# A change to a kernel

A Trainium2 kernel in raw Bass. Each change is traced through the code before it is run; then its result is given, and at the end why.

## The inputs

From the reference program:

~~~python
D_MODEL = 1024
BATCH = 1
SEQ = 512
DEPTH = 1
BLOCK = 128
WINDOW = 128
H_A = 8
KV_A = 2
G_A = H_A // KV_A
DH_A = 64
H_B = 4
DH_B = 64
N_BUCKETS = 32
MAX_EXACT = N_BUCKETS // 2
REL_MAX_DIST = 128
N_BIAS_HEADS = H_A + H_B
N_EXPERTS = 32
TOP_K = 4
D_FF = D_MODEL
SWIGLU_ALPHA = 1.702
SWIGLU_LIMIT = 7.0
MOE_BLOCK = 128
NORM_EPS = 1e-6
SUBLN_EPS = 1e-5
QA_W = H_A * DH_A
KA_W = KV_A * DH_A
VA_W = KV_A * DH_A
QB_W = H_B * 2 * DH_B
KB_W = H_B * 2 * DH_B
VB_W = H_B * 2 * DH_B
SPLIT_SIZES = (QA_W, KA_W, VA_W, QB_W, KB_W, VB_W, D_MODEL, D_MODEL)
IN_W = QA_W + KA_W + VA_W + QB_W + KB_W + VB_W + 2 * D_MODEL
MIX_W = QA_W + H_B * 2 * DH_B
kernel_name = "hybrid_swa_sink_diffattn_moe_block"
_drawn_inputs = setup_inputs
def setup_inputs(seed: int = 0) -> dict:
    key = jax.random.key(seed)
    ks = jax.random.split(key, 22)
    nrm = jax.random.normal
    f32 = jnp.float32
    L, D, E, F = DEPTH, D_MODEL, N_EXPERTS, D_FF
    return {
        "x": nrm(ks[0], (BATCH, SEQ, D), f32),
        "c": nrm(ks[1], (BATCH, D), f32),
        "rel_bias_table": 0.2 * nrm(ks[2], (N_BUCKETS, N_BIAS_HEADS), f32),
        "w_ada": 0.5 * D ** -0.5 * nrm(ks[3], (L, D, 6 * D), f32),
        "b_ada": 0.01 * nrm(ks[4], (L, 6 * D), f32),
        "g_mix_pre": 1.0 + 0.05 * nrm(ks[5], (L, D), f32),
        "g_mix_post": 1.0 + 0.05 * nrm(ks[6], (L, D), f32),
        "g_ffn_pre": 1.0 + 0.05 * nrm(ks[7], (L, D), f32),
        "g_ffn_post": 1.0 + 0.05 * nrm(ks[8], (L, D), f32),
        "w_in": D ** -0.5 * nrm(ks[9], (L, D, IN_W), f32),
        "w_out": MIX_W ** -0.5 * nrm(ks[10], (L, MIX_W, D), f32),
        "attn_sinks": nrm(ks[11], (L, H_A), f32),
        "diff_lambda": 0.1 * nrm(ks[12], (L, 4, DH_B), f32),
        "diff_subln_g": 1.0 + 0.05 * nrm(ks[13], (L, 2 * DH_B), f32),
        "w_router": D ** -0.5 * nrm(ks[14], (L, D, E), f32),
        "b_router": 0.01 * nrm(ks[15], (L, E), f32),
        "w_gate_up": D ** -0.5 * nrm(ks[16], (L, E, D, 2 * F), f32),
        "b_gate_up": 0.01 * nrm(ks[17], (L, E, 2 * F), f32),
        "w_down": F ** -0.5 * nrm(ks[18], (L, E, F, D), f32),
        "b_down": 0.01 * nrm(ks[19], (L, E, D), f32),
    }
def setup_inputs(seed=0):
    import zlib
    import numpy as np
    out = dict(_drawn_inputs(seed))
    spreads = {}
    factors = {'g_ffn_post': 4.284,
     'attn_sinks': 6.561,
     'b_router': 3.691,
     'b_gate_up': 8.0,
     'b_down': 8.0}
    for name, (base, spread) in spreads.items():
        noise = np.random.default_rng([zlib.crc32(name.encode()), seed]).standard_normal(out[name].shape)
        drawn = base * np.exp(spread * noise) if base else spread * noise
        out[name] = __import__('jax').numpy.asarray(drawn.astype(out[name].dtype))
    for name, factor in factors.items():
        out[name] = (out[name] * factor).astype(out[name].dtype)
    return out
~~~

## The kernel

This version passes the check below. Parts that the changes do not touch are left out, as marked.

~~~python
import math
from contextlib import ExitStack
import numpy as np
import concourse.bass as bass
from concourse import mybir
F32 = mybir.dt.float32
F32R = mybir.dt.float32r
BF16 = mybir.dt.bfloat16
I32 = mybir.dt.int32
U32 = mybir.dt.uint32
ALU = mybir.AluOpType
ACT = mybir.ActivationFunctionType
AX_X = mybir.AxisListType.X
P = 128
# ... lines 15 to 18 left out
H_A, KV_A, DH = 8, 2, 64
G_A = H_A // KV_A
H_B = 4
# ... lines 22 to 26 left out
EPS, EPS_SUB = 1e-6, 1e-5
LAM_INIT = 0.8 - 0.6 * math.exp(0.0)
QK_SCALE = DH ** -0.5
MASKED = -1e30
UN = 512
HK = KC // 2
NB = T // P
IN_FLIGHT, AHEAD = 4, 3
# ... lines 35 to 38 left out
C_QA, C_KA, C_QB = 0, H_A * DH, (H_A + 2 * KV_A) * DH
# ... lines 40 to 45 left out
def constants():
# ... lines 47 to 50 left out
    near = (dist >= 0) & (dist < P)
    causal = dist >= 0
    oh = np.zeros((N_BUCKETS + 1, 2, REL), np.float32)
    oh[:N_BUCKETS, 0], oh[N_BUCKETS, 0] = hot * near, ~near
# ... lines 55 to 72 left out
def program(nc, ctx, x, c, rel_bias_table, w_ada, b_ada, g_mix_pre, g_mix_post, g_ffn_pre, g_ffn_post, w_in, w_out,
# ... lines 74 to 77 left out
    def dram(name, shape, dt):
        return nc.dram_tensor(name, shape, dt, kind="Internal").ap()
    bias_d = dram("bias_vectors", (H_A + H_B, REL), F32)
    wide_d = dram("bias_vectors_repeated", (H_A + H_B, P, REL), F32)
# ... lines 82 to 86 left out
    KB = 1024
    def at(name, shape, dt, off):
        return nc.alloc_sbuf_tensor_at(name, shape, dt, offset=base + off)
# ... lines 90 to 97 left out
    otb = at("otb", [P, H_B, T], F32, 24 * KB)
    on = at("on", [P, H_B, P], F32, 32 * KB)
# ... lines 100 to 109 left out
    rawm = [at(f"rawm{s}", [P, 2, D], F32, 8 * s * KB) for s in range(HALVES)]
    wl = [at(f"wl{s}", [P, 2, D], F32R, 8 * s * KB) for s in range(HALVES)]
    wh = [at(f"wh{s}", [P, 2, D], F32R, (96 + 8 * s) * KB) for s in range(SPL)]
    sums = at("sums", [P, TC, D], F32, 32 * KB)
    x1e = at("x1e", [P, TC, D], F32, 48 * KB)
    yo = at("yo", [P, TC, D], F32, 64 * KB)
    junke = at("junke", [P, D], F32, 80 * KB)
    place = at("place", [P, T], F32, 189 * KB)
    tokens = at("tokens", [P, T], F32, 191 * KB)
    qk = at("qk", [P, 12, T], F32, 96 * KB)
    ka2 = at("ka2", [P, KV_A, T], F32, 120 * KB)
    nat = at("nat", [P, TC, 5 * UN], F32, 124 * KB)
    ht = at("ht", [P, KC, T], F32, 124 * KB)
    hx = at("hx", [P, 2, D], F32, 144 * KB)
    mrow = at("mrow", [1, 4, UN], F32, 96 * KB)
    bmods = at("bmods", [1, 4 * UN], F32, 106 * KB)
    gprec = at("gprec", [P, KC], F32, 104 * KB)
    gcol = at("gcol", [P, KC], F32, 104 * KB + 32)
    shcol = at("shcol", [P, KC], F32, 104 * KB + 64)
    xsq = at("xsq", [P, D], F32, 152 * KB)
    xs = at("xs", [P, TC, D], F32, 164 * KB)
    va = at("va", [P, TC, P], F32, 164 * KB)
    toep = at("toep", [P, H_A + H_B, 2 * P], F32, 166 * KB)
    rv = at("rv", [H_A, 2, REL], F32, 166 * KB)
    oh = at("oh", [N_BUCKETS + 1, 2 * REL], F32, 178 * KB)
    acc = at("acc", [P, 6, D], F32, 181 * KB)
    grow1 = at("grow1", [P, D], F32, 181 * KB)
    grow2 = at("grow2", [P, D], F32, 185 * KB)
    gpm = at("gpm", [P, D], F32, 189 * KB)
    shf = at("shf", [P, D], F32, 193 * KB)
    gf = at("gf", [P, D], F32, 197 * KB)
    gpf = at("gpf", [P, D], F32, 201 * KB)
    grow3 = at("grow3", [P, D], F32, 44 * KB)
    xh = at("xh", [P, KC, P], F32R, 128 * KB)
    xl = at("xl", [P, KC, P], F32R, 132 * KB)
    ah = at("ah", [P, KC, P], F32R, 136 * KB)
    al = at("al", [P, KC, P], F32R, 140 * KB)
    actv = at("actv", [P, D], F32, 144 * KB)
    upv = at("upv", [P, D], F32, 148 * KB)
    yb = at("yb", [P, D], F32, 152 * KB)
    xb = at("xb", [P, D], F32, 175 * KB)
    bparts = at("bparts", [96, 2 * D], BF16, 180 * KB)
    bdn = at("bdn", [E, D], F32, 184 * KB)
    hotT = at("hotT", [E, T], F32, 94 * KB)
    inits = at("inits", [P, TC, D], F32, 136 * KB)
    small_at = [205 * KB]
    def small(name, shape, dt):
        n = int(np.prod(shape[1:])) * (2 if dt == BF16 else 4)
        t = at(name, shape, dt, small_at[0])
        small_at[0] += -(-n // 32) * 32
        assert base + small_at[0] <= 229344
        return t
    ident = small("ident", [P, P], F32)
    stab = small("stab", [P, NB * (E + 2), 2], I32)
    stabf = stab[:].bitcast(F32)
    sel = small("sel", [96, E + 1], BF16)
    icur = small("icur", [P, 2], I32)
    tokf = small("tokf", [P, 1], F32)
    warm = small("warm", [P, 1], F32)
    ptab = small("ptab", [1, 2, MORE + 3], I32)
    ntab = small("ntab", [1, 1], I32)
    one = small("one", [P, 1], F32)
    nhalf = small("nhalf", [P, H_B], F32)
    cact = small("cact", [P, KC], F32)
    sinkb = small("sinkb", [P, H_A], F32)
    nsink = small("nsink", [P, H_A], F32)
    farb = small("farb", [P, H_B], F32)
    subg = small("subg", [P, 1], F32)
    subgs = small("subgs", [P, 1], F32)
    nlam0 = small("nlam0", [P, 1], F32)
    nlam = small("nlam", [P, 1], F32)
    tabx = small("tabx", [N_BUCKETS + 1, H_A + H_B], F32)
    rs = small("rs", [P, 3, TC], F32)
    rs1 = small("rs1", [P, 3, TC], F32)
    ccol = at("ccol", [P, KC], F32, 156 * KB)
    csig = at("csig", [P, KC], F32, 156 * KB + 32)
    lp = at("lp", [P, 4, DH], F32, 157 * KB)
    lprod = at("lprod", [P, 2, DH], F32, 158 * KB)
    lsum = at("lsum", [P, 2], F32, 159 * KB)
    lexp = at("lexp", [P, 2], F32, 159 * KB + 32)
# ... lines 190 to 195 stand in the diff
        t = at(name, shape, dt, r_at[0])
        r_at[0] += -(-n // 32) * 32
        assert r_at[0] <= 175 * KB
        return t
    lg = route("lg", [P, TC, E], F32)
    mv = route("mv", [P, TC, 8], F32)
    mi = route("mi", [P, TC, 8], U32)
    ef = route("ef", [P, TC, TOPK], F32)
    hot = route("hot", [P, TC, TOPK, E], F32)
    hotr = route("hotr", [P, TC, TOPK, E], F32)
    mask = route("mask", [P, TC, E], BF16)
    rsel = route("rsel", [P, TC * TOPK], F32)
    dest = route("dest", [P, TC * TOPK], I32)
    rows = route("rows", [P, TC * TOPK, 2], I32)
    rowsf = rows[:].bitcast(F32)
    hotw = route("hotw", [P, TC, E], F32)
    experts = route("experts", [P, E], F32)
    brow = route("brow", [P, E], F32)
    upperf = route("upperf", [P, P], F32)
    upper = route("upper", [P, P], BF16)
    onesb = route("onesb", [P, P], BF16)
    pick = route("pick", [E, 2 * (E + 2)], F32)
    over = route("over", [E, 4], F32)
    wexp = route("wexp", [P, TC, TOPK], F32)
    wsum = route("wsum", [P, 2, TC], F32)
    self_ = route("self", [96, E + 1], F32)
    past = at("past", [1, MORE + 1, E], F32, 160 * KB)
    pastm = at("pastm", [1, MORE + 1, E], F32, 162 * KB)
    plan = at("plan", [1, 4, MORE + 1], F32, 164 * KB)
    nkf = at("nkf", [1, 2 * (E + 2)], F32, 165 * KB)
    ps = ctx.enter_context(nc.psum_tensor("ps", [P, 8, UN], F32))
    def sem(name):
        return ctx.enter_context(nc.semaphore(name))
    bmods_in = sem("bmods_in")
    c_in, x_in, gpre_in, small_in, bada_in = map(sem, ("c_in", "x_in", "gpre_in", "small_in", "bada_in"))
    oh_in, biasv_out, wide_out, toep_in, wo_in, ball_in, grow_in = map(
        sem, ("oh_in", "biasv_out", "wide_out", "toep_in", "wo_in", "ball_in", "grow_in"))
    raw_in = [sem(f"raw_in{s}") for s in range(4)]
    pool_set, one_set, csig_ready, cact_ready, ada_step, raw_used = map(
        sem, ("pool_set", "one_set", "csig_ready", "cact_ready", "ada_step", "raw_used"))
    lam_step, lexp_ready = sem("lam_step"), sem("lexp_ready")
    mrow_ready, col_ps, col_ready, ht_copied = map(sem, ("mrow_ready", "col_ps", "col_ready", "ht_copied"))
    xss_ready, xrs_step, hx_ready, h_ready, ht_ps, hh_ready, hl_ready = map(
        sem, ("xss_ready", "xrs_step", "hx_ready", "h_ready", "ht_ps", "hh_ready", "hl_ready"))
    wh_ready, half0_used, acc_done, evac_done = map(sem, ("wh_ready", "half0_used", "acc_done", "evac_done"))
    rv_ps, rv_ready, tab_ready = sem("rv_ps"), sem("rv_ready"), sem("tab_ready")
    latemod_ps, latemod_ready, shf_ready = sem("latemod_ps"), sem("latemod_ready"), sem("shf_ready")
# ... lines 243 to 248 stand in the diff
        sem, ("sig_gates", "ya_ps", "yb_ps", "y1_ready", "y2_ready", "y_ready", "yss_ready", "yrs_step", "yg_ready",
              "x1_ready"))
    x1ss_ready, x1rs_step, h2x_ready, h2_ready, h2t_ps, h2t_ready, lg_ps, lg_ready = map(
        sem, ("x1ss_ready", "x1rs_step", "h2x_ready", "h2_ready", "h2t_ps", "h2t_ready", "lg_ps", "lg_ready"))
    x1_out, h2_out = [sem("x1_out0"), sem("x1_out1")], [sem("h2_out0"), sem("h2_out1")]
    xr_in = [sem("xr_in0"), sem("xr_in1")]
    route_in, slot_init, route_step, rank_ps, dest_ready, slot_out, slot_in = map(
        sem, ("route_in", "slot_init", "route_step", "rank_ps", "dest_ready", "slot_out", "slot_in"))
    over_ready, nk_ps, nk_ready, wdiff_ready, wexp_ready = map(
        sem, ("over_ready", "nk_ps", "nk_ready", "wdiff_ready", "wexp_ready"))
    y_out, plan_step, plan_ready = map(sem, ("y_out", "plan_step", "plan_ready"))
    junk_step, top_step, dest_step, wsum_step = map(sem, ("junk_step", "top_step", "dest_step", "wsum_step"))
    bias_step = sem("bias_step")
    weight_ready, hotw_ready, hotT_ps, hotT_ready, init_ps, init_ready, sum_init, stab_init, bdn_in, spare_init = map(
        sem, ("weight_ready", "hotw_ready", "hotT_ps", "hotT_ready", "init_ps", "init_ready", "sum_init", "stab_init",
              "bdn_in", "spare_init"))
    hotw_step = sem("hotw_step")
    def halves(ap):
        return ap.rearrange("p (a b) -> p a b", a=2)
    def flat(ap):
        return ap.rearrange("p a b -> p (a b)")
    UNITS = [u for n in range(TC) for u in [("A", n, g) for g in range(KV_A)] + [("B", n, h) for h in range(H_B)]]
    N_T, N_N = 3, 5
    N_W = N_T + N_N
    N_BIAS = 7
    N_SMALL = 9
    def win_half(col, h, n=UN):
        return w_in[0, h * HK * P:(h + 1) * HK * P, col].rearrange("(k p) n -> p k n", p=P)
    def bcast(src, n):
# ... lines 278 to 291 stand in the diff
        return (max(u[1] - 1, 0) if u[0] == "A" else 0), u[1] + 1
    def scores_ps(i):
        w = 2 * (i % 2)
        if UNITS[i][0] == "A":
            lo = P if UNITS[i][1] == 0 else 0
            return ps[:, w:w + 2, :].rearrange("p a (b k) -> p (a b) k", b=2)[:, :, lo:2 * P]
        return ps[:, w:w + 2, :]
    def scores_sb(i):
        if UNITS[i][0] == "A":
            lo = P if UNITS[i][1] == 0 else 0
            return s_sb[i % IN_FLIGHT][:].rearrange("p (a k) -> p a k", a=4)[:, :, lo:2 * P]
        return s_sb[i % IN_FLIGHT][:].rearrange("p (m k) -> p m k", m=2)[:, :, 0:keys(UNITS[i])[1] * P]
    def attention_pe(pe):
        def scores(i):
# ... lines 306 to 312 stand in the diff
                    a, b = place // 2, place % 2
                    lo = (place % 2) * 2 * P + (P if n == 0 else 0)
                    ins = nc.tensor.matmul(ps[:, w + a, lo:lo + (k1 - k0) * P],
                                           qk[64 * a:64 * a + 64, 2 * g + b, n * P:(n + 1) * P],
                                           ka2[64 * a:64 * a + 64, g, k0 * P:k1 * P], start=True, stop=True)
            else:
                for m in range(2):
                    ins = nc.tensor.matmul(ps[:, w + m, 0:(n + 1) * P], qk[64 * m:64 * m + 64, 4 + g, n * P:(n + 1) * P],
                                           qk[64 * m:64 * m + 64, 8 + g, 0:(n + 1) * P], start=True, stop=True)
            ins.then_inc(s_ps, 1)
        def transposed(i):
            kind, n, g = UNITS[i]
            pe.wait_ge(p_ready, i + 1)
            if i == 0:
                pe.wait_ge(latemod_ready, 2)
            if i:
                pe.wait_ge(pt_ready, i)
            if kind == "A":
                for place in range(4):
                    for j in range(1 if n == 0 else 0, 2):
                        ins = nc.tensor.transpose(ps[:, 4 + place // 2, (place % 2 * 2 + j) * P:(place % 2 * 2 + j + 1) * P],
                                                  s_sb[i % IN_FLIGHT][:, (2 * place + j) * P:(2 * place + j + 1) * P], ident[:])
            else:
                for j in range(n + 1):
                    ins = nc.tensor.transpose(ps[:, 4, j * P:(j + 1) * P], s_sb[i % IN_FLIGHT][:, j * P:(j + 1) * P], ident[:])
            ins.then_inc(t_ps, 1)
        def values(i):
            kind, n, g = UNITS[i]
            pe.wait_ge(pt_ready, i + 1)
            if i == 0:
                pe.wait_ge(latemod_ready, 3)
            if kind == "A":
                if n_a(i) > 1:
                    pe.wait_ge(o_ready, n_a(i) - 1)
                if n >= 2 and g == 0:
                    pe.wait_ge(ot_ready, n - 1)
                js = range(1 if n == 0 else 0, 2)
                for place in range(4):
                    a, b = place // 2, place % 2
                    for j in js:
                        ins = nc.tensor.matmul(ps[64 * a:64 * a + 64, 6, b * P:(b + 1) * P],
                                               va[:, n - 1 + j, 64 * g:64 * g + 64],
                                               pt[:, i % 2, (2 * place + j) * P:(2 * place + j + 1) * P],
                                               start=(j == js[0]), stop=(j == 1))
            else:
                if n and g == 0:
                    pe.wait_ge(on_ready, n)
                for j in range(n + 1):
                    ins = nc.tensor.matmul(ps[:, 7, g * P:(g + 1) * P], pt[:, i % 2, j * P:(j + 1) * P],
                                           nat[:, j, g * P:(g + 1) * P], start=(j == 0), stop=(j == n))
            ins.then_inc(o_ps, 1)
        def outputs_transposed(n):
            pe.wait_ge(on_ready, n + 1)
            pe.wait_ge(o_ready, min(2 * n + 4, 2 * TC))
            for h in range(H_B):
                ins = nc.tensor.transpose(ps[:, 6, h * P:(h + 1) * P], on[:, h, :], ident[:])
            ins.then_inc(ot_ps, 1)
        for i in range(AHEAD):
            scores(i)
        for i in range(len(UNITS)):
            transposed(i)
            if i + AHEAD < len(UNITS):
                scores(i + AHEAD)
            values(i)
            if i >= 2 and UNITS[i - 2][0] == "B" and UNITS[i - 2][2] == H_B - 1:
                outputs_transposed(UNITS[i - 2][1])
        outputs_transposed(TC - 1)
    def attention_dve(dve):
        dve.wait_ge(toep_in, 16 * 5)
        def before(i):
            kind, n, g = UNITS[i]
            w = i % IN_FLIGHT
            if i >= IN_FLIGHT:
                dve.wait_ge(t_ps, i - IN_FLIGHT + 1)
            dve.wait_ge(s_ps, i + 1)
            src, dst = scores_ps(i), scores_sb(i)
            if kind == "A":
# ... lines 390 to 396 stand in the diff
                                               ALU.mult, ALU.min).then_inc(mx_step, 1)
                dve.wait_ge(mx_step, total(n_max, i) - 1)
                nc.vector.tensor_tensor(st[:, w, DSK, :], st[:, w, NMX, :], sinkb[:, 4 * g:4 * g + 4],
                                        ALU.add).then_inc(mx_step, 1)
                return
            near = max(n - 1, 0) * P
            width = (n + 1) * P - near
# ... lines 404 to 413 stand in the diff
        def after(i):
            kind, n, g = UNITS[i]
            w = i % IN_FLIGHT
            dst = scores_sb(i)
            width = dst.shape[2]
            dve.wait_ge(exp_ready, total(n_exp, i))
            if kind == "A":
                nc.vector.tensor_tensor(st[:, w, DEN, :], st[:, w, SUM, :], st[:, w, ESK, :], ALU.add).then_inc(den_step, 1)
                dve.wait_ge(den_step, total(n_den, i) - 1)
                nc.vector.reciprocal(st[:, w, FAC, :], st[:, w, DEN, :]).then_inc(den_step, 1)
                dve.wait_ge(den_step, total(n_den, i))
# ... lines 425 to 434 stand in the diff
        def bias_parts(n):
            if n == 0:
                dve.wait_ge(ball_in, 16 * 3)
                dve.wait_ge(latemod_ready, 3)
                nc.vector.tensor_scalar(ball[:, D:2 * D], ball[:, D:2 * D], 1.0, None, ALU.add).then_inc(bias_step, 1)
                dve.wait_ge(bias_step, 1)
                nc.vector.tensor_copy(bparts[:], ball[:]).then_inc(bias_step, 1)
                return
            cut, lo = ((False, 1), (False, 2), (True, 1), (True, 2), (False, 2), (True, 2))[n - 1]
            rows = slice(32 * lo, 32 * lo + 32)
            dve.wait_ge(bias_step, n + 1)
            if cut:
                nc.vector.tensor_copy(bparts[rows, :], ball[rows, :]).then_inc(bias_step, 1)
# ... lines 448 to 457 stand in the diff
                                    sn[:, 2, :].unsqueeze(2).to_broadcast([P, H_B, P]), ALU.mult).then_inc(on_ready, 1)
        for i in range(AHEAD):
            before(i)
        dve.wait_ge(grow_in, 48)
        dve.wait_ge(latemod_ps, 4)
        nc.vector.tensor_tensor(halves(gpf[:]), ps[:, 6:8, :], halves(grow3[:]), ALU.mult).then_inc(latemod_ready, 1)
        after(0)
        for i in range(len(UNITS)):
            if i + 1 < len(UNITS):
                after(i + 1)
            if i + AHEAD < len(UNITS):
                before(i + AHEAD)
            if i and UNITS[i - 1][0] == "B" and UNITS[i - 1][2] == H_B - 1:
                sub_norm(UNITS[i - 1][1])
            if 8 <= i < 8 + N_BIAS:
                bias_parts(i - 8)
        sub_norm(TC - 1)
    def attention_act(act):
        def exps(i):
            kind, n, g = UNITS[i]
# ... lines 478 to 488 stand in the diff
            if i >= 2:
                act.wait_ge(o_ps, i - 1)
            if kind == "A":
                lo = P if n == 0 else 0
                src = ps[:, 4:6, :].rearrange("p a (b k) -> p (a b) k", b=2)[:, :, lo:2 * P]
                dst = pt[:, i % 2, :].rearrange("p (a k) -> p a k", a=4)[:, :, lo:2 * P]
# ... lines 495 to 500 stand in the diff
                                     ps[:, 6, 0:2 * P].rearrange("p (a q) -> p a q", a=2), ACT.Copy).then_inc(o_ready, 1)
            elif g == H_B - 1:
                for h in range(H_B):
                    if n or h:
                        act.wait_ge(osq_ready, H_B * n + h)
                    nc.scalar.activation(osq[:], ps[:, 7, h * P:(h + 1) * P], ACT.Square,
                                         accum_out=sn[:, 0, h:h + 1]).then_inc(osq_ready, 1)
        def outputs_transposed(n):
            act.wait_ge(ot_ps, n + 1)
            nc.scalar.activation(otb[:, :, n * P:(n + 1) * P], ps[:, 6, :].rearrange("p (h q) -> p h q", h=H_B),
                                 ACT.Identity, scale=subgs[:, 0:1]).then_inc(ot_ready, 1)
        for i in range(AHEAD):
            exps(i)
        for i in range(len(UNITS)):
            copies(i)
            if i + AHEAD < len(UNITS):
                exps(i + AHEAD)
            if i >= 2 and UNITS[i - 2][0] == "B" and UNITS[i - 2][2] == H_B - 1:
                outputs_transposed(UNITS[i - 2][1])
# ... lines 520 to 526 stand in the diff
            pe.wait_ge(o_ready, 2 * (t + 1))
            pe.wait_ge(ot_ready, t + 1)
            if t == 0:
                pe.wait_ge(p_ready, len(UNITS))
            for b, (src, free, done) in enumerate(((ota, y1_ready, ya_ps), (otb, y2_ready, yb_ps))):
                if t:
                    pe.wait_ge(free, t)
                for half in range(2):
                    for k in range(4):
                        ins = nc.tensor.matmul(ps[:, 2 * b + half, :], src[:, k, t * P:(t + 1) * P],
                                               wo[:, 4 * b + k, half * UN:(half + 1) * UN], start=(k == 0), stop=(k == 3))
                ins.then_inc(done, 1)
        def router(t):
            pe.wait_ge(h2_ready, t + 1)
            if t == 0:
                pe.wait_ge(pt_ready, len(UNITS))
                pe.wait_ge(ot_ready, TC)
                pe.wait_ge(route_in, 16 * N_ROUTE)
            else:
                pe.wait_ge(h2t_ready, t)
            for k in range(KC):
                ins = nc.tensor.transpose(ps[:, 4 + k // 4, (k % 4) * P:(k % 4 + 1) * P],
                                          h2s[:, t % 2, k * P:(k + 1) * P], ident[:])
            ins.then_inc(h2t_ps, 1)
            pe.wait_ge(h2t_ready, t + 1)
            if t:
                pe.wait_ge(lg_ready, t)
            for k in range(KC):
                ins = nc.tensor.matmul(ps[:, 6, 0:E], h2t[:, k, :], wr[:, k, :], start=(k == 0), stop=(k == KC - 1))
            ins.then_inc(lg_ps, 1)
        def ranks(t):
            pe.wait_ge(route_step, masks_done(t))
            if t:
                pe.wait_ge(dest_step, 2 * t - 1)
            for s in range(t + 1):
                ins = nc.tensor.matmul(ps[:, 7, t * E:(t + 1) * E], upper[:] if s == t else onesb[:],
                                       mask[:, s, :], start=(s == 0), stop=(s == t))
            ins.then_inc(rank_ps, 1)
        def hot_transposed(n):
            pe.wait_ge(hotw_ready, 2 * n + 2)
            pe.wait_ge(h2t_ready, TC - 1 + n)
            for t in range(2 * n, 2 * n + 2):
                ins = nc.tensor.transpose(ps[0:E, 4, t * P:(t + 1) * P], hotw[:, t, :], ident[:])
            ins.then_inc(hotT_ps, 1)
        def sums_begun(n):
            pe.wait_ge(hotT_ready, n + 1)
            if n == 0:
                pe.wait_ge(bdn_in, 16)
            for t in range(2 * n, 2 * n + 2):
                if n == 0:
                    pe.wait_ge((y1_ready, y2_ready)[t], TC)
                else:
                    pe.wait_ge(init_ready, t - 1)
                for half in range(2):
                    ins = nc.tensor.matmul(ps[:, 2 * (t % 2) + half, :], hotT[:, t * P:(t + 1) * P],
                                           bdn[:, half * UN:(half + 1) * UN], start=True, stop=True)
                ins.then_inc(init_ps, 1)
        branches(0)
        for t in range(TC):
            if t + 1 < TC:
                branches(t + 1)
            if t:
                ranks(t - 1)
            if t == TC - 1:
                hot_transposed(0)
                sums_begun(0)
            router(t)
        ranks(TC - 1)
        pe.wait_ge(lg_ready, TC)
        for t in range(TC):
            ins = nc.tensor.matmul(ps[0:E, 6, 0:1], mask[:, t, :], onesb[:, 0:1], start=(t == 0), stop=(t == TC - 1))
        ins.then_inc(rank_ps, 1)
        hot_transposed(1)
        pe.wait_ge(over_ready, 4)
        nc.tensor.matmul(ps[0:1, 5, 0:2 * (E + 2)], over[:, 3:4], pick[:], start=True, stop=True).then_inc(nk_ps, 1)
        sums_begun(1)
    def masks_done(t):
        return 3 + 3 * (t + 1)
    def merge_act(act):
        for t in range(TC):
            nc.scalar.activation(nat[:, t, UN:], nat[:, t, UN:], ACT.Sigmoid).then_inc(sig_gates, 1)
        n_junk = [0]
        def square(src, dst):
            if n_junk[0]:
                act.wait_ge(junk_step, n_junk[0])
            nc.scalar.activation(junk[:], src, ACT.Square, accum_out=dst).then_inc(junk_step, 1)
            n_junk[0] += 1
        for t in range(TC):
# ... lines 615 to 627 left out
            nc.scalar.activation(wexp[:, t, :], wexp[:, t, :], ACT.Exp, accum_out=wsum[:, 0, t:t + 1]).then_inc(wexp_ready, 1)
# ... lines 629 to 641 left out
    def merge_dve(dve):
        def chosen(t):
# ... lines 644 to 654 left out
            with nc.allow_low_precision(reason="sums of 0 and 1 that are 0 or 1"):
                nc.vector.tensor_reduce(mask[:, t, :], hot[:, t, :, :].rearrange("p j e -> p e j"), AX_X,
                                        ALU.add).then_inc(route_step, 1)
        def weighted(t):
            dve.wait_ge(wexp_ready, t + 1)
            nc.vector.reciprocal(wsum[:, 1, t:t + 1], wsum[:, 0, t:t + 1]).then_inc(wsum_step, 1)
# ... lines 661 to 663 left out
        def hot_weighted(t):
# ... lines 665 to 670 left out
            nc.vector.tensor_reduce(hotw[:, t, :], hotr[:, t, :, :].rearrange("p j e -> p e j"), AX_X,
                                    ALU.add).then_inc(hotw_ready, 1)
        def dests(t):
# ... lines 674 to 679 left out
            nc.vector.tensor_reduce(rsel[:, TOPK * t:TOPK * (t + 1)], hotr[:, t, :, :], AX_X, ALU.add).then_inc(dest_step, 1)
            dve.wait_ge(dest_step, 2 * t + 2)
            nc.vector.scalar_tensor_tensor(dest[:, TOPK * t:TOPK * (t + 1)], rsel[:, TOPK * t:TOPK * (t + 1)], float(E),
                                           ef[:, t, :], ALU.mult, ALU.add).then_inc(dest_ready, 1)
# ... lines 684 to 689 left out
        for t in range(TC):
# ... lines 691 to 700 left out
            nc.vector.tensor_tensor(y1[:, w, :], y1[:, w, :], y2[:, w, :], ALU.add).then_inc(y_ready, 1)
            dve.wait_ge(junk_step, 2 * t + 1)
            nc.vector.tensor_scalar(rs[:, 1, t:t + 1], rs[:, 0, t:t + 1], 1.0 / D, EPS, ALU.mult,
                                    ALU.add).then_inc(yrs_step, 1)
# ... lines 705 to 710 left out
            nc.vector.tensor_tensor(x1s[:, w, :], x1s[:, w, :], y2[:, w, :], ALU.add).then_inc(x1_ready, 1)
            dve.wait_ge(junk_step, 2 * t + 2)
            nc.vector.tensor_scalar(rs1[:, 1, t:t + 1], rs1[:, 0, t:t + 1], 1.0 / D, EPS, ALU.mult,
                                    ALU.add).then_inc(x1rs_step, 1)
# ... lines 715 to 722 left out
            nc.vector.tensor_tensor(h2s[:, w, :], y1[:, w, :], shf[:], ALU.add).then_inc(h2_ready, 1)
# ... lines 724 to 726 left out
            nc.vector.tensor_tensor(lg[:, t, :], ps[:, 6, 0:E], brow[:], ALU.add).then_inc(lg_ready, 1)
# ... lines 728 to 735 left out
        nc.vector.tensor_reduce(over[:, 3:4], over[:, 0:3], AX_X, ALU.add).then_inc(over_ready, 1)
        dve.wait_ge(nk_ps, 1)
        nc.vector.tensor_copy(nkf[:], ps[0:1, 5, 0:2 * (E + 2)]).then_inc(nk_ready, 1)
    def plan_dve(dve):
# ... lines 740 to 745 left out
        nc.vector.tensor_reduce(plan[:, 0, :], past[:], AX_X, ALU.add).then_inc(plan_step, 1)
# ... lines 747 to 749 left out
        nc.vector.tensor_reduce(plan[:, 1, :], pastm[:], AX_X, ALU.add).then_inc(plan_step, 1)
# ... lines 751 to 753 left out
        nc.vector.scalar_tensor_tensor(plan[:, 3, :], plan[:, 2, :], float(E + 2), plan[:, 0, :], ALU.mult,
                                       ALU.add).then_inc(plan_step, 1)
# ... lines 756 to 760 left out
        nc.vector.tensor_scalar(ptab[:, 1, 2:], plan[:, 3, :], float(E + 3), None, ALU.add).then_inc(plan_step, 1)
# ... lines 762 to 765 left out
    def merge_pool(pool, power):
        pool.wait_ge(pt_ready, len(UNITS))
# ... lines 768 to 788 left out
        for t in range(TC):
            power(rs[:, 2, t:t + 1], rs[:, 1, t:t + 1], yrs_step, 2 * t + 1)
            power(rs1[:, 2, t:t + 1], rs1[:, 1, t:t + 1], x1rs_step, 2 * t + 1)
# ... lines 792 to 797 left out
    def merge_sync(sp):
        sp.wait_ge(t_ps, len(UNITS))
# ... lines 800 to 815 left out
    half_used, wh_done, wl_done = map(sem, ("half_used", "wh_done", "wl_done"))
    rawm_in = raw_in + [sem(f"rawm_in{s}") for s in range(4, HALVES)]
    xg_in, xt_done, xh_done, xl_done, gcur, scur = map(sem, ("xg_in", "xt_done", "xh_done", "xl_done", "gcur", "scur"))
    g_ready, u_ready, act_ready, at_done, ah_done, al_done, y_copied = map(
        sem, ("g_ready", "u_ready", "act_ready", "at_done", "ah_done", "al_done", "y_copied"))
    passed, tokens_in, scur_last = sem("passed"), sem("tokens_in"), sem("scur_last")
    warmed = sem("warmed")
# ... lines 823 to 839 left out
    def load_half(sp, v, src):
        sp.dma_start(rawm[v][:], src).then_inc(rawm_in[v], 16)
# ... lines 842 to 894 left out
    def experts_pe(pe):
        def transposed(src, done):
            for k in range(KC):
                ins = nc.tensor.transpose(TURNED[:, k // 4, (k % 4) * P:(k % 4 + 1) * P], src[:, k * P:(k + 1) * P], ident[:])
# ... lines 899 to 957 left out
    def experts_act(act):
# ... lines 959 to 983 left out
        def outputs(p, halves_used, first=False):
# ... lines 985 to 988 left out
            nc.scalar.activation(yb[:], flat(DOWNED), ACT.Identity, scale=stabf[:, bass.ds(column, 1), 1]).then_inc(y_copied, 1)
# ... lines 990 to 1070 left out
    def experts_pool(pool):
# ... lines 1072 to 1086 left out
        def scatter(p, done=scur):
# ... lines 1088 to 1092 left out
            pool.indirect_dma_start(out=sum_d, out_offset=bass.IndirectOffsetOnAxis(ap=column(1, p, done, p - (E - 1) if done is scur else 1), axis=0),
                                    in_=yb[:], in_offset=None, bounds_check=T + P - 1, oob_is_err=True,
                                    compute_op=ALU.add).then_inc(y_out, 16)
# ... lines 1096 to 1114 left out
    tokf_ready, place_ready, last_ps, sums_in, x1e_in, fin_out = map(
        sem, ("tokf_ready", "place_ready", "last_ps", "sums_in", "x1e_in", "fin_out"))
    comb_step, fsq_ready, frs_step, fg_ready, fin_ready = map(
        sem, ("comb_step", "fsq_ready", "frs_step", "fg_ready", "fin_ready"))
# ... lines 1119 to 1126 left out
    def final_pool(pool, power):
        for t in range(TC):
            power(rs1[:, 2, t:t + 1], rs1[:, 1, t:t + 1], frs_step, 2 * t + 1)
    def final_dve(dve, further):
# ... lines 1131 to 1135 left out
        def summed(t):
# ... lines 1137 to 1139 left out
            nc.vector.tensor_tensor(halves(yo[:, t, :]), ps[:, 2 * t:2 * t + 2, :], halves(sums[:, t, :]),
                                    ALU.add).then_inc(comb_step, 1)
        def finished(t):
            dve.wait_ge(fsq_ready, t + 1)
            nc.vector.tensor_scalar(rs1[:, 1, t:t + 1], rs1[:, 0, t:t + 1], 1.0 / D, EPS, ALU.mult,
                                    ALU.add).then_inc(frs_step, 1)
# ... lines 1146 to 1150 left out
            nc.vector.scalar_tensor_tensor(x1e[:, t, :], yo[:, t, :], rs1[:, 2, t:t + 1], x1e[:, t, :], ALU.mult,
                                           ALU.add).then_inc(fin_ready, 1)
# ... lines 1153 to 1156 left out
    def final_act(act):
        for t in range(TC):
# ... lines 1159 to 1161 left out
            nc.scalar.activation(junke[:], yo[:, t, :], ACT.Square, accum_out=rs1[:, 0, t:t + 1]).then_inc(fsq_ready, 1)
# ... lines 1163 to 1177 left out
    def _(sp):
        def load(slot, g, src, n=UN):
            if not isinstance(g, int) or g >= 4:
                sp.wait_ge(raw_used, g - 3)
            sp.dma_start(raw[:, slot, :, 0:n], src).then_inc(raw_in[slot], 16)
# ... lines 1183 to 1210 left out
    def _(act):
# ... lines 1212 to 1221 left out
        for t in range(TC):
            if t:
                act.wait_ge(xss_ready, t)
            nc.scalar.activation(xsq[:], xs[:, t, :], ACT.Square, accum_out=rs[:, 0, t:t + 1]).then_inc(xss_ready, 1)
# ... lines 1226 to 1251 left out
        def unit(u, dst, last=False):
# ... lines 1253 to 1257 left out
            for k in range(4):
                act.wait_ge(acc_done, 5 + 4 * u + k + 1)
                nc.scalar.activation(dst(u, k), ps[:, k, :], ACT.Copy).then_inc(evac_done, 1)
# ... lines 1261 to 1276 left out
    def _(pe):
        on_all = one[:, 0:1].to_broadcast([P, P])
        accf = acc[:].rearrange("p a b -> p (a b)")
        def spread(j, bank, signal=None):
# ... lines 1281 to 1318 left out
        def three(dst, a_h, a_l, b_h, b_l, first, last):
            nc.tensor.matmul(dst, a_h, b_h, start=first, stop=False)
            nc.tensor.matmul(dst, a_h, b_l, start=False, stop=False)
            return nc.tensor.matmul(dst, a_l, b_h, start=False, stop=last)
# ... lines 1323 to 1345 left out
        nc.tensor.matmul(ps[0:H_B, 7, 0:REL], tabx[:, H_A:H_A + H_B], oh[:, REL:2 * REL], start=True,
# ... lines 1347 to 1386 left out
    def _(dve):
# ... lines 1388 to 1397 left out
        nc.vector.tensor_reduce(lsum[:], lprod[:], AX_X, ALU.add).then_inc(lam_step, 1)
# ... lines 1399 to 1401 left out
        nc.vector.tensor_scalar(nlam0[:], lexp[:, 1:2], -LAM_INIT, None, ALU.add).then_inc(lam_step, 1)
        dve.wait_ge(lam_step, 5)
        nc.vector.tensor_tensor(nlam[:], nlam0[:], lexp[:, 0:1], ALU.subtract).then_inc(lam_step, 1)
        dve.wait_ge(bada_in, 16)
        dve.wait_ge(cact_ready, 1)
        def ada(a, h, slot, arrivals, g, last_g):
            dve.wait_ge(raw_in[slot], 16 * arrivals)
            dst = accf[:, bass.ds(a * UN, UN)]
            for k in range(HK):
# ... lines 1411 to 1414 left out
                ins = nc.vector.scalar_tensor_tensor(dst, raw[:, slot, k, :], cact[:, HK * h + k:HK * h + k + 1], dst,
                                                     ALU.mult, ALU.add)
                ins.then_inc(raw_used if k == HK - 1 else ada_step, 1)
        dve.wait_ge(xss_ready, TC)
        nc.vector.tensor_scalar(rs[:, 1, :], rs[:, 0, :], 1.0 / D, EPS, ALU.mult, ALU.add).then_inc(xrs_step, 1)
# ... lines 1420 to 1434 left out
        nc.vector.scalar_tensor_tensor(gcol[:], ps[:, 4, KC:2 * KC], 1.0, gprec[:], ALU.add, ALU.mult).then_inc(col_ready, 1)
# ... lines 1436 to 1440 left out
        for k in range(KC):
            nc.vector.tensor_scalar(ht[:, k, :], ht[:, k, :], gcol[:, k:k + 1], shcol[:, k:k + 1], ALU.mult,
                                    ALU.add).then_inc(h_ready, 1)
# ... lines 1444 to 1448 left out
        for b in range(2):
            n = (H_A, H_B)[b]
# ... lines 1451 to 1467 left out
        nc.vector.scalar_tensor_tensor(halves(gf[:]), ps[:, 4:6, :], 1.0, halves(grow2[:]), ALU.add,
# ... lines 1469 to 1474 left out
    def _(pool):
# ... lines 1476 to 1478 left out
        for g in range(KV_A):
            for a in range(2):
                src = bass.AP(tensor=attn_sinks.tensor, offset=attn_sinks.offset + 4 * g + a, ap=[[0, P], [2, 2]])
                pool.dma_start(sinkb[:, 4 * g + 2 * a:4 * g + 2 * a + 2], src, allow_slow_non_contiguous=True).then_inc(small_in, 16)
        pool.dma_start(farb[:], bcast(rel_bias_table[N_BUCKETS - 1, H_A:H_A + H_B], H_B)).then_inc(small_in, 16)
        pool.dma_start(subg[:], diff_subln_g[0].rearrange("(p a) -> p a", a=1)).then_inc(small_in, 16)
        pool.dma_start(lp[:].rearrange("p a b -> p (a b)"),
                       bcast(diff_lambda[0].rearrange("a b -> (a b)"), 4 * DH)).then_inc(small_in, 16)
        pool.wait_ge(pool_set, 1)
        pool.dma_start(acc[0:1, :, :].rearrange("p a b -> p (a b)"), b_ada).then_inc(bada_in, 16)
        def power(dst, src, done, n):
            pool.wait_ge(done, n)
            nc.gpsimd.tensor_tensor(dst, src, nhalf[:, 0:src.shape[1]], ALU.pow).then_inc(done, 1)
        pool.wait_ge(one_set, 2)
        power(rs[:, 2, :], rs[:, 1, :], xrs_step, 1)
# ... lines 1494 to 1500 left out
        pool.dma_start(bias_d[H_A:H_A + H_B, :], rv[0:H_B, 1, :]).then_inc(biasv_out, 16)
        pool.wait_ge(biasv_out, 32)
        pool.dma_start(wide_d, bass.AP(tensor=bias_d.tensor, offset=bias_d.offset,
                                       ap=[[REL, H_A + H_B], [0, P], [1, REL]])).then_inc(wide_out, 16)
# ... lines 1505 to 1512 left out
        pool.dma_start(toep[:, H_A:H_A + H_B, :], shifted(H_A, 1, H_B)).then_inc(toep_in, 16)
# ... lines 1514 to 1517 left out
        attention_pool(pool, power)
        merge_pool(pool, power)
        experts_pool(pool)
        final_pool(pool, power)
# ... lines 1522 to 1524 left out
def kernel(**inputs):
# ... lines 1526 to 1531 left out
    for name in _INS:
        a = _np.ascontiguousarray(inputs[name])
        arrays[f"in_{name}"] = a
        args.append(nc.dram_tensor(f"in_{name}", a.shape, _mybir.dt.from_np(a.dtype), kind="ExternalInput").ap())
    out = nc.dram_tensor("out_0", (1, T, D), F32, kind="ExternalOutput").ap()
# ... lines 1537 to 1539 left out
~~~

## The check

Each version is built for the chip and then run in the instruction-level simulator with its race detector on. The run must end, and the outputs must be finite and agree with the reference within bounds. A version can fail by a data race, a semaphore race, a deadlock, NaN or inf, wrong values, a read of memory that it has not written, or a refusal by the build. The simulator fills memory that was never written with NaN and refuses most reads of bytes that still belong to an earlier tile.

## Change 1, to the kernel above

~~~diff
--- before.py
+++ after.py
@@ -190,6 +190,8 @@
     st = at("st", [P, IN_FLIGHT, 8, 4], F32, 35 * KB)
     NMX, MX, DSK, ESK, SUM, DEN, FAC = range(7)
     sn = at("sn", [P, 3, H_B], F32, 35 * KB + 512)
+    bsum = at("bsum", [P, 2, H_B], F32, 35 * KB + 576)
+    beps = at("beps", [P, H_B], F32, 35 * KB + 608)
     r_at = [166 * KB]
     def route(name, shape, dt):
         n = int(np.prod(shape[1:])) * (2 if dt == BF16 else 4)
@@ -243,6 +245,7 @@
     s_ps, s_ready, mx_step, exp_ready, den_step, p_ready, t_ps, pt_ready, o_ps, o_ready = map(
         sem, ("s_ps", "s_ready", "mx_step", "exp_ready", "den_step", "p_ready", "t_ps", "pt_ready", "o_ps",
               "o_ready"))
+    far_ready = sem("far_ready")
     osq_ready, sn_ready, on_ready, ot_ps, ot_ready = map(
         sem, ("osq_ready", "sn_ready", "on_ready", "ot_ps", "ot_ready"))
     sig_gates, ya_ps, yb_ps, y1_ready, y2_ready, y_ready, yss_ready, yrs_step, yg_ready, x1_ready = map(
@@ -278,14 +281,16 @@
         return bass.AP(tensor=src.tensor, offset=src.offset, ap=[[0, P], [1, n]])
     def total(count, i):
         return sum(count(u) for u in UNITS[:i + 1])
-    def n_scores(u):
-        return 2 if u[0] == "B" and u[1] >= 2 else 1
+    def has_far(u):
+        return u[0] == "B" and u[1] >= 2
+    def n_far(i):
+        return sum(has_far(u) for u in UNITS[:i + 1])
     def n_max(u):
         return 3 if u[0] == "A" else 2
     def n_exp(u):
         return 5 if u[0] == "A" else 2
     def n_den(u):
-        return 2 if u[0] == "A" else 3
+        return 2
     def n_a(i):
         return sum(u[0] == "A" for u in UNITS[:i + 1])
     def keys(u):
@@ -306,7 +311,9 @@
             kind, n, g = UNITS[i]
             w = 2 * (i % 2)
             if i >= 2:
-                pe.wait_ge(s_ready, total(n_scores, i - 2))
+                pe.wait_ge(s_ready, i - 1)
+                if n_far(i - 2):
+                    pe.wait_ge(far_ready, n_far(i - 2))
             if kind == "A":
                 k0, k1 = keys(UNITS[i])
                 for place in range(4):
@@ -390,7 +397,7 @@
                 lo = P if n == 0 else 0
                 nc.vector.scalar_tensor_tensor(dst, src, QK_SCALE, toep[:, 4 * g:4 * g + 4, lo:2 * P], ALU.mult,
                                                ALU.add).then_inc(s_ready, 1)
-                dve.wait_ge(s_ready, total(n_scores, i))
+                dve.wait_ge(s_ready, i + 1)
                 nc.vector.tensor_reduce(st[:, w, MX, :], dst, AX_X, ALU.max).then_inc(mx_step, 1)
                 dve.wait_ge(mx_step, total(n_max, i) - 2)
                 nc.vector.scalar_tensor_tensor(st[:, w, NMX, :], st[:, w, MX, :], -1.0, nsink[:, 4 * g:4 * g + 4],
@@ -404,10 +411,9 @@
             tile = toep[:, H_A + g:H_A + g + 1, 2 * P - width:2 * P].to_broadcast([P, 2, width])
             nc.vector.scalar_tensor_tensor(dst[:, :, near:near + width], src[:, :, near:near + width], QK_SCALE, tile,
                                            ALU.mult, ALU.add).then_inc(s_ready, 1)
+            dve.wait_ge(s_ready, i + 1)
             if near:
-                nc.vector.tensor_scalar(dst[:, :, 0:near], src[:, :, 0:near], QK_SCALE, farb[:, g:g + 1], ALU.mult,
-                                        ALU.add).then_inc(s_ready, 1)
-            dve.wait_ge(s_ready, total(n_scores, i))
+                dve.wait_ge(far_ready, n_far(i))
             nc.vector.tensor_reduce(st[:, w, MX, 0:2], dst, AX_X, ALU.max).then_inc(mx_step, 1)
             dve.wait_ge(mx_step, total(n_max, i) - 1)
             nc.vector.tensor_scalar(st[:, w, NMX, 0:2], st[:, w, MX, 0:2], -1.0, None, ALU.mult).then_inc(mx_step, 1)
@@ -425,10 +431,10 @@
                 nc.vector.tensor_tensor(dst, dst, st[:, w, FAC, :].unsqueeze(2).to_broadcast([P, 4, width]),
                                         ALU.mult).then_inc(p_ready, 1)
                 return
-            nc.vector.reciprocal(st[:, w, FAC, 0:2], st[:, w, SUM, 0:2]).then_inc(den_step, 1)
-            dve.wait_ge(den_step, total(n_den, i) - 2)
-            nc.vector.tensor_tensor(st[:, w, DEN, 0:1], st[:, w, FAC, 1:2], nlam[:], ALU.mult).then_inc(den_step, 1)
-            nc.vector.tensor_scalar(dst[:, 0, :], dst[:, 0, :], st[:, w, FAC, 0:1], None, ALU.mult).then_inc(den_step, 1)
+            nc.vector.reciprocal(st[:, w, FAC, 1:2], st[:, w, SUM, 1:2]).then_inc(den_step, 1)
+            dve.wait_ge(den_step, total(n_den, i) - 1)
+            nc.vector.scalar_tensor_tensor(st[:, w, DEN, 0:1], st[:, w, FAC, 1:2], nlam[:, 0:1], bsum[:, n % 2, g:g + 1],
+                                           ALU.mult, ALU.mult).then_inc(den_step, 1)
             dve.wait_ge(den_step, total(n_den, i))
             nc.vector.scalar_tensor_tensor(dst[:, 0, :], dst[:, 1, :], st[:, w, DEN, 0:1], dst[:, 0, :], ALU.mult,
                                            ALU.add).then_inc(p_ready, 1)
@@ -448,10 +454,13 @@
             else:
                 nc.vector.tensor_tensor(ball[rows, :], ball[rows, :], bparts[rows, :], ALU.subtract).then_inc(bias_step, 1)
         def sub_norm(n):
+            nc.vector.scalar_tensor_tensor(beps[:], bsum[:, n % 2, :], EPS_SUB, bsum[:, n % 2, :], ALU.mult,
+                                           ALU.mult).then_inc(sn_ready, 1)
+            dve.wait_ge(sn_ready, 3 * n + 1)
             dve.wait_ge(osq_ready, H_B * (n + 1))
-            nc.vector.tensor_scalar(sn[:, 1, :], sn[:, 0, :], 1.0 / (2 * DH), EPS_SUB, ALU.mult,
-                                    ALU.add).then_inc(sn_ready, 1)
-            dve.wait_ge(sn_ready, 2 * n + 2)
+            nc.vector.scalar_tensor_tensor(sn[:, 1, :], sn[:, 0, :], 1.0 / (2 * DH), beps[:], ALU.mult,
+                                           ALU.add).then_inc(sn_ready, 1)
+            dve.wait_ge(sn_ready, 3 * n + 3)
             if n:
                 dve.wait_ge(ot_ps, n)
             nc.vector.tensor_tensor(on[:], ps[:, 7, :].rearrange("p (h d) -> p h d", h=H_B),
@@ -478,11 +487,21 @@
             w = i % IN_FLIGHT
             dst = scores_sb(i)
             act.wait_ge(mx_step, total(n_max, i))
+            if kind == "B" and n >= 2:
+                act.wait_ge(on_ready, n - 1)
             for m in range(dst.shape[1]):
+                sums_to = bsum[:, n % 2, g:g + 1] if kind == "B" and m == 0 else st[:, w, SUM, m:m + 1]
                 nc.scalar.activation(dst[:, m, :], dst[:, m, :], ACT.Exp, bias=st[:, w, NMX, m:m + 1],
-                                     accum_out=st[:, w, SUM, m:m + 1]).then_inc(exp_ready, 1)
+                                     accum_out=sums_to).then_inc(exp_ready, 1)
             if kind == "A":
                 nc.scalar.activation(st[:, w, ESK, :], st[:, w, DSK, :], ACT.Exp).then_inc(exp_ready, 1)
+        def far(i):
+            kind, n, g = UNITS[i]
+            near = (n - 1) * P
+            act.wait_ge(s_ps, i + 1)
+            act.wait_ge(t_ps, i - IN_FLIGHT + 1)
+            nc.scalar.activation(scores_sb(i)[:, :, 0:near], scores_ps(i)[:, :, 0:near], ACT.Identity, scale=QK_SCALE,
+                                 bias=farb[:, g:g + 1]).then_inc(far_ready, 1)
         def copies(i):
             kind, n, g = UNITS[i]
             act.wait_ge(t_ps, i + 1)
@@ -495,6 +514,8 @@
             else:
                 src, dst = ps[:, 4, 0:(n + 1) * P], pt[:, i % 2, 0:(n + 1) * P]
             nc.scalar.activation(dst, src, ACT.Copy).then_inc(pt_ready, 1)
+            if i + AHEAD < len(UNITS) and has_far(UNITS[i + AHEAD]):
+                far(i + AHEAD)
             act.wait_ge(o_ps, i + 1)
             if kind == "A":
                 nc.scalar.activation(ota[:, 2 * g:2 * g + 2, n * P:(n + 1) * P],
@@ -520,7 +541,7 @@
         outputs_transposed(TC - 1)
     def attention_pool(pool, power):
         for n in range(TC):
-            power(sn[:, 2, :], sn[:, 1, :], sn_ready, 2 * n + 1)
+            power(sn[:, 2, :], sn[:, 1, :], sn_ready, 3 * n + 2)
     def merge_pe(pe):
         pe.wait_ge(wo_in, 32)
         def branches(t):
~~~

### Trace

1. The diff, in order.
 - New SBUF `bsum` [P,2,H_B] at 35 KB+576 and `beps` [P,H_B] at 35 KB+608.
 - New semaphore `far_ready`.
 - `n_scores` goes, `has_far` and `n_far` come. `n_den` becomes 2 for every unit.
 - PE `scores(i)` waits `s_ready >= i-1`, and `far_ready` where `n_far(i-2)` is nonzero.
 - DVE `before`: the far `tensor_scalar` is removed and replaced by a wait on `far_ready`.
 - DVE `after` for B: no scaling of `dst[:, 0, :]`. `DEN` becomes FAC1 * nlam * `bsum`.
 - `sub_norm`: the epsilon becomes `beps`, and `sn_ready` counts 3 per n.
 - ACT `exps`: the m=0 sum goes to `bsum`, with a wait on `on_ready`.
 - ACT `far(i)` is new, called from `copies`.
 - Pool waits `3 * n + 2`.

2. Space. `st` takes 4*8*4*4 = 512 bytes from 35 KB and `sn` takes 48 bytes to 35 KB+560. `bsum` takes 32 bytes, 576 to 608, and `beps` takes 16, to 624. They overlap neither each other nor `st` nor `sn`. Several neighbouring allocations are left out, so whether another buffer sits at 576 cannot be shown. Nothing printed collides during attention.

3. Does the algebra hold? Before, p = e0/s0 + nlam*e1/s1. Now `dst[:,0]` = e0 + (nlam*s0/s1)*e1 = s0*p. The values matmul gives o' = s0*o per query row, and query rows are the partitions of bank 7 and of `bsum`. The mean of o'^2 is s0^2 times the old mean, and `beps` is EPS_SUB*s0*s0, so `on` = o'/sqrt(s0^2*(mean+eps)), the old value. Since the bias is minus the row maximum, s0 lies between 1 and 512, so nothing overflows. The values agree.

4. Who writes `bsum` before its reads? `exps(i)` writes column g of slot `n % 2` with `accum_out=sums_to`, incrementing `exp_ready`. `after(i)` waits `exp_ready >= total(n_exp, i)`, which covers both B activations. `sub_norm(n)` runs after `after` of all four heads. For n=2, unit 14 reuses slot 0. ACT first waits `on_ready >= 1`, reached only at the end of `sub_norm(0)`, whose `beps` read precedes it through `sn_ready`. For n=3 the threshold is 2, `sub_norm(1)`. Both reuses are ordered.

5. `sn_ready` counts. For n=0: `beps` gives 1, DVE waits 1; the `sn[:,1]` write gives 2, pool waits 2; pool's `power` increments the same semaphore to 3, DVE waits 3. For n=3 the values are 10, 11, 12. Pool cannot increment before DVE's second step, so no wait has two possible producers. `beps` is rewritten only after the previous n has reached 3n+3.

6. `den_step` counts. A still makes two increments and waits `total-1`, then `total`. B makes two (reciprocal, DEN) and waits likewise. The DEN operands are one pointer scalar and two [P,1] SBUF tensors, all from partition 0, which is legal and starts in one quadrant.

7. Can the new waits deadlock? The first far unit is 14 (B, n=2, g=0). ACT issues `far(14)` inside `copies(11)`, needing `s_ps >= 15` and `t_ps >= 11`. PE issues `scores(14)` after `transposed(11)`, needing `s_ready >= 13`, from `before(12)` at DVE trip 9. `transposed(11)` needs `p_ready` 12, from `after(11)` at DVE trip 10. DVE waits `far_ready >= 1` in `before(14)` at trip 11, after `after(12)`, whose exps were queued at ACT trip 9. `exps(14)` follows `copies(11)` and needs `on_ready` 1, from DVE trip 6. No cycle.
 Middle: `far(15)` in `copies(12)` needs `scores(15)`, which needs `s_ready >= 14` from DVE trip 10. Last: unit 23 is far in `copies(20)`, its scores wait `s_ready >= 22` and `far_ready >= n_far(21)` = 6, issued at `copies(18)`. `exps(20)` at ACT trip 17 needs `on_ready` 2 from DVE trip 12. It all advances.

8. Does `far` overwrite a slot in use? `scores_sb(i)` is slot i%4, last read by `transposed(i-4)`. The wait `act.wait_ge(t_ps, i - IN_FLIGHT + 1)` is 11 for unit 14, the transposes of unit 10. DVE writes columns 128:384 of each map and ACT 0:128, disjoint bytes. The maximum follows both through `s_ready` and `far_ready`. The next writer of the scores banks, `scores(i+2)`, waits for both.

9. Is `farb` there for its new reader? It is a pool DMA counted on `small_in`. ACT's own wait is not printed, but `far(14)` waits `t_ps`, which follows DVE's `p_ready`. DVE consumed other `small_in` inputs, `lp` and `nsink`, long before, though its wait lines are left out. No printed line opposes this ordering.

10. Which engines read the scores banks now? For unit 14, w = 0, so `scores_ps(14)` is banks 0 and 1. DVE runs `nc.vector.scalar_tensor_tensor(dst[:, :, near:near + width], src[:, :, near:near + width], ...)` on columns 128:384 of both, after `t_ps >= 11` and `s_ps >= 15`. ACT runs `nc.scalar.activation(scores_sb(i)[:, :, 0:near], scores_ps(i)[:, :, 0:near], ACT.Identity, ...)` on columns 0:128 of the same two banks, after those same two thresholds. Does either wait for the other? DVE's `far_ready` wait stands after its PSUM read has been issued. ACT has no wait on `s_ready` in `far`. So nothing orders the two reads.

11. Does read against read matter? The columns differ and no byte is written, so it is no ordinary data race. The Trainium skill's page on PSUM states, however, that any two of TensorE, ScalarE and VectorE on one bank and 32-partition quadrant at once raise `PSUM_COLLISION`, a ScalarE read against a VectorE read included, and disjoint columns too. Both reads span all 128 partitions. In the old code both reads were on DVE, so the pair could not meet. All eight far units (14 to 17, 20 to 23) have this exposure, and both engines are released by the same `s_ps` increment.

12. Weighing. Values, counts, slot reuse and progress all close. The open item is the unordered pair of bank reads in step 10. Whether the detector treats two reads as a bank conflict is the remaining doubt; if it does not, the version passes. By the stated hardware rule the pair is a bank conflict, so the forecast is a race, with a sizeable chance of a pass.

Verdict before the run: it fails with a data race (chance of passing: 42 in 100).

### Result

The version failed with a data race.

~~~text
PsumBankConflict: PSUM bank conflict (core 0): DVE READ(ps) and the earlier Activation READ(ps) both use PSUM bank 0, partitions 0-31, and nothing orders them: the earlier instruction is Activation instruction #153 and engine DVE is only synchronized with Activation instructions through #146.
Prior Instruction I-3308 : ACT Activation wait:S[t_ps]>=11 out=[dt.float32@s_sb2_56_set:[[1024, 128], [512, 2], [1, 128]]] in=[dt.float32@ps_set:[[4096, 128], [512, 2], [1, 128]], dt.float32@farb_155_set:[[4, 128], [1, 1]], 0.125, 0] func=ActivationFunctionType.Identity  update:S[far_ready]++1
Current Instruction I-16740 : DVE TensorScalarPtr wait:S[s_ps]>=15 out=[dt.float32@s_sb2_56_set+128:[[1024, 128], [512, 2], [1, 256]]] in=[dt.float32@ps_set+128:[[4096, 128], [512, 2], [1, 256]], 0.125, dt.float32@toep_119_set+2048:[[3072, 128], [0, 2], [1, 256]]] op0=AluOpType.mult reverse0=False op1=AluOpType.add reverse1=False apply_transpose=False is_tensor_scalar_addr=False is_scalar_tensor_tensor=True is_tensor_tensor_scan=False negate_second_output=False  update:S[s_ready]++1
~~~

## Trying a fix

Step 10 found it: I-3308 is `far(14)` on `t_ps` >= 11, and I-16740 is the near read on `s_ps` >= 15. They share bank 0, partitions 0-31; DVE is synchronized only through Activation #146, not #153. The ACT read must follow `s_ready`.

~~~diff
--- before.py
+++ after.py
@@ -499,5 +499,5 @@
             kind, n, g = UNITS[i]
             near = (n - 1) * P
-            act.wait_ge(s_ps, i + 1)
+            act.wait_ge(s_ready, i + 1)
             act.wait_ge(t_ps, i - IN_FLIGHT + 1)
             nc.scalar.activation(scores_sb(i)[:, :, 0:near], scores_ps(i)[:, :, 0:near], ACT.Identity, scale=QK_SCALE,
~~~

`s_ready` >= i+1 means that the near read of unit i has ended, and it implies `s_ps` >= i+1. DVE increments it before waiting on `far_ready`, so no cycle forms: `before(14)` at trip 11 needs only `exps(12)` from ACT trip 9, and `sub_norm(1)` comes at trip 12. Later `s_ready` increments follow the counted ones. The remaining risk is a hidden overlap of `bsum` or `beps` with an unprinted buffer, or wrong values. Chance of passing: 89 in 100.

The patched version passed the check.

The run confirms that ordering ACT's far read behind `s_ready` clears the fault; the version was not run on a chip. It cures the fault: a unit's near and far reads use the same two banks on all partitions, and they can no longer overlap. "The ACT read must follow `s_ready`" is too strong: a `far_ready` wait before DVE's read would also order them. "Needs only `exps(12)`" is false: `scores(14)` also follows `transposed(11)`, which needs `pt_ready` 11 from `copies(10)`.

## Why change 1 failed

The deciding rule is on the Trainium skill's PSUM page: two engines on one bank and quadrant at once collide, reads included. The page measured a ScalarE read against a VectorE read, at disjoint columns too: status 1004 and mostly wrong data. A chip run would be exposed whenever the reads overlap. Before the change the far part was DVE's own `tensor_scalar`, so one engine made both reads.

The trace in hindsight. Step 10 decided it, and step 11 supplied the rule.

Recounted: far units 14 to 17 and 20 to 23, `n_far(21)` = 6, `sn_ready` 10 to 12 for n=3, and `bsum` bytes 576 to 608 all hold. The patched version's pass agrees with the algebra of step 3 and the counts of steps 5 and 6.

Step 12's doubt, whether the detector counts two reads, is settled: it does. Step 2 rests on allocations left out. Step 9 rests on wait lines left out, and no printed load writes its `nsink`; the printed `small_in` loads are `sinkb`, `farb`, `subg` and `lp`.

To carry over. When a change puts two of TensorE, VectorE and ScalarE on one PSUM bank in the same 32-partition quadrant, as when part of a read moves from VectorE to ScalarE, check that one engine's access is ordered behind the other's, directly or through a third engine, before it is issued. Disjoint columns and the absence of any write do not help, and a wait placed after the read comes too late.
